# Input layer norm spread over ScalarE, VectorE and GpSimd, with finer waits into the first transposes and matmuls

A Trainium2 kernel in raw Bass, reviewed for correctness before it was run.

## The reference

~~~python
import math
import jax, jax.numpy as jnp
from jax import lax
import numpy as np
D_MODEL = 2048
BATCH = 1
SEQ = 256
DEPTH = 1
CHUNK = 64
N_META = 16
LEFT_PAD = CHUNK - N_META
Q_BLOCK = 128
MLA_HEADS = 16
Q_LORA = 512
KV_LORA = 512
QK_NOPE = 128
QK_ROPE = 64
V_HEAD = 128
MLA_WIDTH = MLA_HEADS * V_HEAD
MLA_SCALE = (QK_NOPE + QK_ROPE) ** -0.5
RET_HEADS = 8
RET_DK = 256
RET_DV = 256
RET_WIDTH = RET_HEADS * RET_DV
ROPE_BASE = 10000.0
IN_SIZES = (Q_LORA, KV_LORA, QK_ROPE, RET_HEADS * RET_DK, RET_HEADS * RET_DK, RET_WIDTH, RET_WIDTH, D_MODEL, D_MODEL)
IN_WIDTH = sum(IN_SIZES)
N_GROUPS = 4
EXPERTS_PER_GROUP = 8
N_EXPERTS = N_GROUPS * EXPERTS_PER_GROUP
TOP_K = 2
D_FF_EXPERT = 512
MOE_BLOCK = 128
ALPHA = (2.0 * DEPTH) ** 0.25
BETA = (8.0 * DEPTH) ** -0.25
LN_EPS = 1e-5
kernel_name = 'hybrid_mla_retention_hmoe_deepnorm'
def layer_norm(x, g, b):
    xf = x.astype(jnp.float32)
    mu = jnp.mean(xf, -1, keepdims=True)
    var = jnp.mean(jnp.square(xf - mu), -1, keepdims=True)
    y = (xf - mu) * lax.rsqrt(var + LN_EPS) * g.astype(jnp.float32) + b.astype(jnp.float32)
    return y.astype(x.dtype)
def rms_norm(x, g):
    xf = x.astype(jnp.float32)
    y = xf * lax.rsqrt(jnp.mean(jnp.square(xf), -1, keepdims=True) + LN_EPS) * g.astype(jnp.float32)
    return y.astype(x.dtype)
def rope_tables(pos, dim):
    inv = ROPE_BASE ** (-jnp.arange(0, dim, 2, dtype=jnp.float32) / dim)
    ang = pos.astype(jnp.float32)[:, None] * inv[None, :]
    return jnp.cos(ang), jnp.sin(ang)
def apply_rope(x, cos, sin):
    xf = x.astype(jnp.float32)
    x1, x2 = jnp.split(xf, 2, axis=-1)
    return jnp.concatenate([x1 * cos - x2 * sin, x2 * cos + x1 * sin], axis=-1).astype(x.dtype)
def split_columns(t, sizes):
    outs, start = [], 0
    for s in sizes:
        outs.append(t[..., start:start + s])
        start += s
    return outs
def mla_branch(c_q, c_kv, k_r, w_uq, w_ukv, cq_g, ckv_g, cos, sin, valid, cid):
    bn, lp, _ = c_q.shape
    q = (rms_norm(c_q, cq_g) @ w_uq).reshape(bn, lp, MLA_HEADS, QK_NOPE + QK_ROPE)
    q_nope = q[..., :QK_NOPE]
    q_rope = apply_rope(q[..., QK_NOPE:], cos[:, None, :], sin[:, None, :])
    kv = (rms_norm(c_kv, ckv_g) @ w_ukv).reshape(bn, lp, MLA_HEADS, QK_NOPE + V_HEAD)
    k_nope, v = kv[..., :QK_NOPE], kv[..., QK_NOPE:]
    k_rope = apply_rope(k_r, cos, sin)
    nb = lp // Q_BLOCK
    def to_blocks(t):
        return t.reshape(bn, nb, Q_BLOCK, *t.shape[2:]).swapaxes(0, 1)
    def attend(args):
        qn, qr, qcid = args
        s = (jnp.einsum('bqhd,bkhd->bhqk', qn, k_nope) + jnp.einsum('bqhd,bkd->bhqk', qr, k_rope)).astype(jnp.float32) * MLA_SCALE
        mask = valid[None, :] & (cid[None, :] <= qcid[:, None])
        s = jnp.where(mask[None, None], s, -1e30)
        p = jax.nn.softmax(s, axis=-1).astype(v.dtype)
        return jnp.einsum('bhqk,bkhd->bqhd', p, v)
    o = lax.map(attend, (to_blocks(q_nope), to_blocks(q_rope), cid.reshape(nb, Q_BLOCK)))
    return o.swapaxes(0, 1).reshape(bn, lp, MLA_WIDTH)
def retention_branch(q, k, v, g, gn_g, cos, sin):
    bn, lp, _ = q.shape
    q = apply_rope(q.reshape(bn, lp, RET_HEADS, RET_DK), cos[:, None, :], sin[:, None, :]).astype(jnp.float32)
    k = apply_rope(k.reshape(bn, lp, RET_HEADS, RET_DK), cos[:, None, :], sin[:, None, :]).astype(jnp.float32) * (RET_DK ** -0.5)
    v = v.reshape(bn, lp, RET_HEADS, RET_DV).astype(jnp.float32)
    log_gamma = jnp.log(1.0 - 2.0 ** (-5.0 - jnp.arange(RET_HEADS, dtype=jnp.float32)))
    j = jnp.arange(CHUNK, dtype=jnp.float32)
    diff = j[:, None] - j[None, :]
    intra = jnp.where(diff[None] >= 0, jnp.exp(jnp.maximum(diff, 0.0)[None] * log_gamma[:, None, None]), 0.0)
    xi = jnp.exp((j + 1.0)[:, None] * log_gamma[None, :])
    zeta = jnp.exp((CHUNK - 1.0 - j)[:, None] * log_gamma[None, :])
    gamma_chunk = jnp.exp(CHUNK * log_gamma)
    nc = lp // CHUNK
    def chunks(t):
        return t.reshape(bn, nc, CHUNK, RET_HEADS, t.shape[-1]).swapaxes(0, 1)
    def step(state, inp):
        qc, kc, vc = inp
        s = jnp.einsum('bnhd,bmhd->bhnm', qc, kc) * intra[None]
        o = jnp.einsum('bhnm,bmhe->bnhe', s, vc) + jnp.einsum('bnhd,bhde->bnhe', qc, state) * xi[None, :, :, None]
        state = state * gamma_chunk[None, :, None, None] + jnp.einsum('bmhd,bmhe->bhde', kc * zeta[None, :, :, None], vc)
        return state, o
    state0 = jnp.zeros((bn, RET_HEADS, RET_DK, RET_DV), jnp.float32)
    _, o = lax.scan(step, state0, (chunks(q), chunks(k), chunks(v)))
    o = o.swapaxes(0, 1).reshape(bn, lp, RET_HEADS, RET_DV)
    mu = jnp.mean(o, -1, keepdims=True)
    var = jnp.mean(jnp.square(o - mu), -1, keepdims=True)
    o = ((o - mu) * lax.rsqrt(var + LN_EPS)).reshape(bn, lp, RET_WIDTH) * gn_g.astype(jnp.float32)
    return (jax.nn.silu(g.astype(jnp.float32)) * o).astype(g.dtype)
def mixer_stage(h, w_in, w_uq, w_ukv, cq_g, ckv_g, ret_gn_g, w_pa, w_pb, w_out):
    bn, length, _ = h.shape
    lp = -(-(LEFT_PAD + length) // Q_BLOCK) * Q_BLOCK
    hp = jnp.pad(h, ((0, 0), (LEFT_PAD, lp - LEFT_PAD - length), (0, 0)))
    proj = hp @ w_in
    c_q, c_kv, k_r, rq, rk, rv, rg, ga, gb = split_columns(proj, IN_SIZES)
    idx = jnp.arange(lp)
    cid = idx // CHUNK
    valid = (idx >= LEFT_PAD) & (idx < LEFT_PAD + length)
    pos = idx - LEFT_PAD
    cos_a, sin_a = rope_tables(pos, QK_ROPE)
    cos_b, sin_b = rope_tables(pos, RET_DK)
    o_a = mla_branch(c_q, c_kv, k_r, w_uq, w_ukv, cq_g, ckv_g, cos_a, sin_a, valid, cid)
    o_b = retention_branch(rq, rk, rv, rg, ret_gn_g, cos_b, sin_b)
    sl = slice(LEFT_PAD, LEFT_PAD + length)
    merged = jax.nn.sigmoid(ga[:, sl]) * (o_a[:, sl] @ w_pa) + jax.nn.sigmoid(gb[:, sl]) * (o_b[:, sl] @ w_pb)
    return merged @ w_out
def grouped_expert_ffn(xf, e_id, w1, w3, w2):
    n_tok, d = xf.shape
    n_assign = e_id.shape[0]
    n_blocks = -(-n_assign // MOE_BLOCK) + N_EXPERTS
    cap = n_blocks * MOE_BLOCK
    order = jnp.argsort(e_id)
    e_sorted = e_id[order]
    counts = jnp.bincount(e_id, length=N_EXPERTS)
    starts = jnp.cumsum(counts) - counts
    padded = (counts + MOE_BLOCK - 1) // MOE_BLOCK * MOE_BLOCK
    p_end = jnp.cumsum(padded)
    p_start = p_end - padded
    slot_sorted = (p_start[e_sorted] + jnp.arange(n_assign) - starts[e_sorted]).astype(jnp.int32)
    slot = jnp.zeros((n_assign,), jnp.int32).at[order].set(slot_sorted)
    tok_of_slot = jnp.full((cap,), n_tok, jnp.int32).at[slot].set(jnp.arange(n_assign, dtype=jnp.int32) // TOP_K)
    x_slots = jnp.concatenate([xf, jnp.zeros((1, d), xf.dtype)], axis=0)[tok_of_slot].reshape(n_blocks, MOE_BLOCK, d)
    blk_e = jnp.minimum(jnp.searchsorted(p_end, jnp.arange(n_blocks) * MOE_BLOCK, side='right'), N_EXPERTS - 1)
    def ffn(args):
        xb, e = args
        return (jax.nn.silu(xb @ w1[e]) * (xb @ w3[e])) @ w2[e]
    y = lax.map(ffn, (x_slots, blk_e)).reshape(cap, d)
    return y[slot]
def hier_moe(h, w_group, b_group, w_expert, b_expert, w1, w3, w2):
    bn, length, d = h.shape
    n_tok = bn * length
    xf = h.reshape(n_tok, d)
    tok = jnp.arange(n_tok)
    g_logits = (xf @ w_group).astype(jnp.float32)
    g_sel = jnp.argmax(g_logits + b_group.astype(jnp.float32), axis=-1)
    g_prob = jax.nn.softmax(g_logits, axis=-1)[tok, g_sel]
    e_logits = (xf @ w_expert).astype(jnp.float32).reshape(n_tok, N_GROUPS, EXPERTS_PER_GROUP)[tok, g_sel]
    e_bias = b_expert.astype(jnp.float32).reshape(N_GROUPS, EXPERTS_PER_GROUP)[g_sel]
    _, e_local = lax.top_k(e_logits + e_bias, TOP_K)
    e_w = jax.nn.softmax(jnp.take_along_axis(e_logits, e_local, axis=-1), axis=-1) * g_prob[:, None]
    e_id = (g_sel[:, None] * EXPERTS_PER_GROUP + e_local).reshape(-1).astype(jnp.int32)
    y = grouped_expert_ffn(xf, e_id, w1, w3, w2)
    out = jnp.einsum('nkd,nk->nd', y.reshape(n_tok, TOP_K, d), e_w.astype(y.dtype))
    return out.reshape(bn, length, d)
def setup_inputs(seed: int = 0) -> dict:
    key = jax.random.key(seed)
    ks = jax.random.split(key, 24)
    f32 = jnp.float32
    def nrm(k, shape, scale):
        return jax.random.normal(k, shape, f32) * scale
    return {
        'x': nrm(ks[0], (BATCH, SEQ, D_MODEL), 1.0),
        'meta': nrm(ks[1], (N_META, D_MODEL), 1.0),
        'ln_in_g': 1.0 + nrm(ks[2], (D_MODEL,), 0.02),
        'ln_in_b': nrm(ks[3], (D_MODEL,), 0.02),
        'w_in': nrm(ks[4], (DEPTH, D_MODEL, IN_WIDTH), D_MODEL ** -0.5),
        'w_uq': nrm(ks[5], (DEPTH, Q_LORA, MLA_HEADS * (QK_NOPE + QK_ROPE)), Q_LORA ** -0.5),
        'w_ukv': nrm(ks[6], (DEPTH, KV_LORA, MLA_HEADS * (QK_NOPE + V_HEAD)), KV_LORA ** -0.5),
        'cq_g': 1.0 + nrm(ks[7], (DEPTH, Q_LORA), 0.02),
        'ckv_g': 1.0 + nrm(ks[8], (DEPTH, KV_LORA), 0.02),
        'ret_gn_g': 1.0 + nrm(ks[9], (DEPTH, RET_WIDTH), 0.02),
        'w_pa': nrm(ks[10], (DEPTH, MLA_WIDTH, D_MODEL), BETA * MLA_WIDTH ** -0.5),
        'w_pb': nrm(ks[11], (DEPTH, RET_WIDTH, D_MODEL), BETA * RET_WIDTH ** -0.5),
        'w_out': nrm(ks[12], (DEPTH, D_MODEL, D_MODEL), BETA * D_MODEL ** -0.5),
        'ln1_g': 1.0 + nrm(ks[13], (DEPTH, D_MODEL), 0.02),
        'ln1_b': nrm(ks[14], (DEPTH, D_MODEL), 0.02),
        'w_group': nrm(ks[15], (DEPTH, D_MODEL, N_GROUPS), D_MODEL ** -0.5),
        'b_group': nrm(ks[16], (DEPTH, N_GROUPS), 0.01),
        'w_expert': nrm(ks[17], (DEPTH, D_MODEL, N_EXPERTS), D_MODEL ** -0.5),
        'b_expert': nrm(ks[18], (DEPTH, N_EXPERTS), 0.01),
        'w1': nrm(ks[19], (DEPTH, N_EXPERTS, D_MODEL, D_FF_EXPERT), D_MODEL ** -0.5),
        'w3': nrm(ks[20], (DEPTH, N_EXPERTS, D_MODEL, D_FF_EXPERT), D_MODEL ** -0.5),
        'w2': nrm(ks[21], (DEPTH, N_EXPERTS, D_FF_EXPERT, D_MODEL), BETA * D_FF_EXPERT ** -0.5),
        'ln2_g': 1.0 + nrm(ks[22], (DEPTH, D_MODEL), 0.02),
        'ln2_b': nrm(ks[23], (DEPTH, D_MODEL), 0.02),
    }
def reference(x, meta, ln_in_g, ln_in_b, w_in, w_uq, w_ukv, cq_g, ckv_g, ret_gn_g, w_pa, w_pb, w_out, ln1_g, ln1_b, w_group, b_group, w_expert, b_expert, w1, w3, w2, ln2_g, ln2_b):
    bn = x.shape[0]
    h = jnp.concatenate([jnp.broadcast_to(meta[None].astype(x.dtype), (bn, N_META, D_MODEL)), x], axis=1)
    h = layer_norm(h, ln_in_g, ln_in_b)
    for l in range(DEPTH):
        mix = mixer_stage(h, w_in[l], w_uq[l], w_ukv[l], cq_g[l], ckv_g[l], ret_gn_g[l], w_pa[l], w_pb[l], w_out[l])
        h = layer_norm(ALPHA * h + mix, ln1_g[l], ln1_b[l])
        ffn = hier_moe(h, w_group[l], b_group[l], w_expert[l], b_expert[l], w1[l], w3[l], w2[l])
        h = layer_norm(ALPHA * h + ffn, ln2_g[l], ln2_b[l])
    return h[:, N_META:]
_drawn_inputs = setup_inputs
def setup_inputs(seed=0):
    import zlib
    import numpy as np
    out = dict(_drawn_inputs(seed))
    spreads = {}
    factors = {'w_uq': 2.671,
     'cq_g': 8.0,
     'ckv_g': 8.0,
     'ret_gn_g': 32.166,
     'b_expert': 16.603,
     'ln2_g': 22.495,
     'ln2_b': 22.981,
     'b_group': 40.806}
    for name, (base, spread) in spreads.items():
        noise = np.random.default_rng([zlib.crc32(name.encode()), seed]).standard_normal(out[name].shape)
        drawn = base * np.exp(spread * noise) if base else spread * noise
        out[name] = __import__('jax').numpy.asarray(drawn.astype(out[name].dtype))
    for name, factor in factors.items():
        out[name] = (out[name] * factor).astype(out[name].dtype)
    return out
~~~

## The kernel before

This version passed the check below.

Parts that the change does not touch are left out, as marked.

~~~python
from contextlib import ExitStack
import concourse.bass as bass
from concourse import mybir
F32 = mybir.dt.float32
F32R = mybir.dt.float32r
I32 = mybir.dt.int32
U32 = mybir.dt.uint32
ALU = mybir.AluOpType
ACT = mybir.ActivationFunctionType
AXX = mybir.AxisListType.X
P = 128
D_MODEL = 2048
KD = D_MODEL // P
N_META = 16
SEQ = 256
TT = SEQ // P
LT = N_META + SEQ
X0, X1 = N_META, N_META + P
EPS = 1e-5
ALPHA = 2.0 ** 0.25
H_MLA, NOPE, ROPE, VH = 16, 128, 64, 128
RANK = 512
KR = RANK // P
MLA_SCALE = (NOPE + ROPE) ** -0.5
MLA_PAIRS = H_MLA // 2
H_RET, DK = 8, 256
RET_PAIRS = H_RET // 2
C_CQ, C_CKV, C_KR = 0, 512, 1024
LAT_BANK, SS_BANK = (0, 4), (6, 5)
C_RQ = C_KR + ROPE
C_RK, C_RV, C_RG = C_RQ + 2048, C_RQ + 4096, C_RQ + 6144
C_GA, C_GB = C_RQ + 8192, C_RQ + 10240
N_GROUPS, PER_GROUP = 4, 8
N_EXP = N_GROUPS * PER_GROUP
FF = 512
KF = FF // P
SLOTS = 64
ROUNDS = SEQ // SLOTS
U = 2048
RING1 = 4
RING2 = 8
HELD = 4
N_CKV = 0
N_CQ = N_CKV + 4
N_KR = N_CQ + 4
N_KV = N_KR + 1
N_Q = N_KV + MLA_PAIRS
N_GA = N_Q + MLA_PAIRS
N_PA = N_GA + 16
N_RET = N_PA + 16
N_GB = N_RET + 16 * RET_PAIRS
N_OUT = N_GB + 32
N_UNITS = N_OUT + 16
# ... lines 54 to 68 left out
def moe_trunk(nc, ins, out):
# ... lines 70 to 78 left out
    def sem(name):
        return ctx.enter_context(nc.semaphore(name))
    with ctx:
# ... lines 82 to 126 left out
        st = place("st", [P, 2, 3 * P], R0 + 6144)
        stm = place("stm", [N_META, 2, SEQ], R0 + 9216)
        sil = place("sil", [P, TT, 512], R0 + 11264)
        onat = place("onat", [P, 2, TT, DK], R0 + 15360)
        obt = place("obt", [P, 2, SEQ], R0 + 19456)
        K0 = 204800
        ident = place("ident", [P, P], K0)
        rot = place("rot", [P, P], K0 + 512)
        ones = place("ones", [P, P], K0 + 1024)
        cos_b = place("cos_b", [P, LT], K0 + 2560)
        sin_b = place("sin_b", [P, LT], K0 + 3648)
        kr = place("kr", [P, LT], K0 + 4736)
        rowmask = place("rowmask", [1, P], K0 + 5824)
        rowmask_r = place("rowmask_r", [1, P], K0 + 5824, F32R)
        ones_r = place("ones_r", [1, 64], 203904, F32R)
        lngb = place("lngb", [P, 2, KD], K0 + 6336)
        lng, lnb = lngb[:, 0, :], lngb[:, 1, :]
        cg = place("cg", [P, 2, KR], K0 + 6464)
        gng = place("gng", [P, KD], K0 + 6496)
        bst = place("bst", [P, 3, 4, 6], K0 + 6560)
        mv = place("mv", [P, 3, 2], K0 + 6848)
        var = place("var", [P, 4], K0 + 6880)
        rstd = place("rstd", [P, 4], K0 + 6912)
        half = place("half", [P, 4], K0 + 6944)
        gst = place("gst", [P, TT, 6], K0 + 6976)
        gmv = place("gmv", [P, 2, TT, 2], K0 + 7040)
        marks = place("marks", [P, 8], K0 + 7808)
        gap = place("gap", [P, 1], K0 + 7072 + 512)
        grow = place("grow", [2 * KD, P], K0 + 7072)
        nmu0 = place("nmu0", [P, TT], K0 + 7776)
        rs0 = place("rs0", [P, TT], K0 + 7840)
        xr = place("xr", [P, TT, D_MODEL], 98304)
        gr = place("gr", [P, 2, D_MODEL], 114688)
        ps = ctx.enter_context(nc.psum_tensor("ps", [P, 8, 512], F32))
        s_const = sem("s_const")
        s_x = [sem(f"s_x{t}") for t in range(TT + 1)]
        s_msk = sem("s_msk")
        s_raw = [sem(f"s_raw{i}") for i in range(RING1)]
        s_wh = sem("s_wh")
        s_wl = sem("s_wl")
        s_wused = sem("s_wused")
        s_half = sem("s_half")
        s_var = sem("s_var")
        s_rstd = sem("s_rstd")
        s_xn = sem("s_xn")
        s_tr = sem("s_tr")
        s_hv = sem("s_hv")
        s_hh = sem("s_hh")
        s_hl = sem("s_hl")
        s_lat = sem("s_lat")
        s_ss = sem("s_ss")
        s_sv = sem("s_sv")
        s_sq = sem("s_sq")
        s_cn = sem("s_cn")
        s_ch = sem("s_ch")
        s_cl = sem("s_cl")
        s_krc = sem("s_krc")
        s_krot = sem("s_krot")
        s_kr = sem("s_kr")
        s_gt0 = sem("s_gt0")
        s_gc0 = sem("s_gc0")
        s_gst = sem("s_gst")
        s_rd = sem("s_rd")
        s_rx = [sem(f"s_rx{j}") for j in range(4)]
        s_dve = sem("s_dve")
        s_qc = sem("s_qc")
        s_kc = sem("s_kc")
# ... lines 194 to 221 left out
        w_pa, w_pb, w_out = ins["w_pa"][0], ins["w_pb"][0], ins["w_out"][0]
        def rows(w, u, c0, width=512):
            return w[512 * u:512 * (u + 1), bass.ds(c0, width)].rearrange("(k p) n -> p k n", p=P)
        def unit_view(t, slot, width=512):
            return t[:, slot, 0:4 * width].rearrange("p (k n) -> p k n", k=4)
        CONSTS = [(ident[:, :], ins["ident"]), (lng[:, :], ins["ln_in_g"]),
# ... lines 228 to 232 left out
        N_CONST = len(CONSTS)
        XR = (10, 22)
        X_SPLIT = [sum(y not in XR for y in range(x)) for x in range(25)]
        PAIRS = N_EXP // 2
        SCRATCH_ROWS = 2 * SEQ
        OUTSIDE = 4 * SCRATCH_ROWS
# ... lines 239 to 293 left out
        gscr = nc.dram_tensor("gscr", (2, D_MODEL), F32).ap()
        yscr = nc.dram_tensor("yscr", (SCRATCH_ROWS, D_MODEL), F32).ap()
# ... lines 296 to 359 left out
        G_AT = (4, 6, 8, 10, 16, 18, 20, 22)
        FIRST_BANK = (7, 6, 5, 4, 3, 2, 7, 6)
        G_FIRST = (8, 9, 10, 11, 16, 18, 20, 22)
        def sync_experts(sp):
            def load(turn, x, src):
# ... lines 365 to 370 left out
                else:
                    if n == RING2:
                        sp.wait_ge(s_h1, TT)
                        sp.wait_ge(s_lg, 1)
                        sp.dma_start(ln2g[:, :], ins["ln2_g"].broadcast_to([P, D_MODEL])).then_inc(s_ln2, 16)
                    done(sp, turn, x - RING2)
                sp.dma_start(unit_view(raw2, slot2(x)) if len(src.shape) == 3 else raw2[:, slot2(x), :],
# ... lines 378 to 405 left out
            for t in range(TT):
                for r in range(2):
                    sp.dma_start(yrow[:, t, r, :], yscr[SEQ * r + P * t:SEQ * r + P * (t + 1), :]).then_inc(s_y[2 * t + r], 16)
            sp.dma_start(ln2b[:, :], ins["ln2_b"].broadcast_to([P, D_MODEL])).then_inc(s_ln2b, 16)
            rows_out = out[0].rearrange("(t p) d -> p t d", p=P)
            for i in range(2 * TT):
# ... lines 412 to 414 left out
            sp.wait_ge(s_res, 16 * 2 * TT)
        def stage_constants(pool):
            pool.wait_ge(s_m, 9)
            for dst, src in ((ln1g[:, :], ins["ln1_g"].broadcast_to([P, D_MODEL])),
                             (ln1b[:, :], ins["ln1_b"].broadcast_to([P, D_MODEL])),
# ... lines 420 to 424 left out
                             (fold[:, :], ins["fold"]), (order[:, :], ins["order"])):
                pool.dma_start(dst, src).then_inc(s_c2, 16)
            for dst, src in ((g1t, ins["ln1_g"]), (b1t, ins["ln1_b"])):
                pool.dma_start(dst[:, :], src.rearrange("a (k p) -> p (a k)", p=P),
                               allow_slow_non_contiguous=True).then_inc(s_c2, 16)
            nc.gpsimd.iota(tokm[:, :], [[P, TT]], -OUTSIDE, 1,
                           allow_small_or_imprecise_dtypes=True).then_inc(s_tok, 1)
        def pool_experts(pool):
            def scatter(filled, par):
                pool.wait_ge(s_h1, TT)
                pool.wait_ge(s_ye[par], filled)
                pool.indirect_dma_start(yscr[:, :], bass.IndirectOffsetOnAxis(dest[0:SLOTS, par:par + 1], 0),
                                        yall[0:SLOTS, par, :], None, bounds_check=SCRATCH_ROWS - 1,
# ... lines 438 to 442 left out
            pairs(1, PAIRS + 1)
            pool.wait_ge(s_nx, 1)
            more = pool.value_load(nxi[0:1, 0:1], min_val=0, max_val=ROUNDS - 1)
            with pool.If(more > 0):
                pairs(PAIRS + 1, PAIRS * (more + 1) + 1)
            for par in range(2):
                pool.wait_ge(s_scat[par], 16 * PAIRS * (more + 1))
            nc.gpsimd.tensor_tensor(marks[:, 5:6], half[:, 0:1], half[:, 0:1], ALU.mult).then_inc(s_all, 1)
        def scalar_experts(act):
            def hi(turn, x):
                if x % 24 in XR:
                    return
# ... lines 455 to 459 left out
                nc.scalar.activation(wh2[:, x % HELD, :], raw2[:, slot2(x), :], ACT.Copy).then_inc(s_wh2, 1)
            def gathered(g, par, q, bank=None):
                act.wait_ge(s_gt, 8 * g + q + 1)
                nc.scalar.activation(xg[:, par, 2 * q:2 * q + 2, :, :],
# ... lines 464 to 472 left out
            def outputs(turn, x, j, par, before_):
                done(act, turn, x)
                need(act, s_scat[par], 16 * before_)
                nc.scalar.activation(yall[0:SLOTS, par, :].rearrange("p (b c) -> p b c", b=4), ps[0:SLOTS, 2:6, :],
                                     ACT.Copy, scale=wsc[0:SLOTS, par:par + 1]).then_inc(s_yc, 1)
            def pair(turn, par, first=False, early=None):
                for x in body(first):
                    k = step(x, first)
# ... lines 481 to 499 left out
                    for q in range(8):
                        if k == (G_FIRST if first else G_AT)[q]:
                            gathered(turn + 1, 1 - par, q)
            def one_round(turn, early=None):
                if not early:
                    for x in range(HELD):
# ... lines 506 to 535 left out
            act.wait_ge(s_acc, 1)
            nc.scalar.activation(yrow[:, 0, 0, :], acc[:, 0, :], ACT.Identity, accum_out=mv[:, 0, 0:1]).then_inc(s_sum, 1)
            act.wait_ge(s_mean, 1)
            nc.scalar.activation(yrow[:, 0, 1, :], acc[:, 0, :], ACT.Square, bias=negmu[:, 0:1],
                                 accum_out=mv[:, 0, 1:2]).then_inc(s_sq2, 1)
        def vector_experts(dve, own):
            for t in range(TT):
                s = nc.vector.bn_aggr(mv[:, t, :], bst[:, t, :, :].rearrange("p a b -> p (a b)"))
            own.after(s)
            nc.vector.tensor_scalar_add(var[:, 0:2], mv[:, 0:2, 1], EPS).then_inc(s_var, 1)
            own.after(nc.vector.tensor_scalar_mul(negmu[:, :], mv[:, 0:2, 0], -1.0))
            dve.wait_ge(s_c2, 16 * 12)
# ... lines 548 to 551 left out
            own.after(s)
            dve.wait_ge(s_rstd, 2 * RET_PAIRS + 4)
            def stream(t):
                nc.vector.scalar_tensor_tensor(mrg[:, t, :], mrg[:, t, :], rstd[:, t:t + 1], ln1b[:, :], ALU.mult,
                                               ALU.add).then_inc(s_h1, 1)
            def stream_rest(t):
                dve.wait_ge(s_xh1, t + 1)
                nc.vector.tensor_tensor(xl1[:, t, :, :], mrg[:, t, :].rearrange("q (p k) -> q k p", k=KD),
                                        xh1[:, t, :, :].bitcast(F32), ALU.subtract).then_inc(s_xl1, 1)
            def lo(turn, x):
                if x % 24 in XR:
                    return
                dve.wait_ge(s_wh2, split_units(turn, x) + 1)
                nc.vector.tensor_tensor(wl2[:, slot2(x), :], raw2[:, slot2(x), :], wh2[:, x % HELD, :].bitcast(F32),
                                        ALU.subtract).then_inc(s_wl2, 1)
            for t in range(TT):
                stream(t)
# ... lines 569 to 577 left out
            G, E = N_GROUPS, N_EXP
# ... lines 579 to 617 left out
            def combine_weights():
                own.after(nc.vector.tensor_reduce(rs[:, 2:4], gl, AXX, ALU.max))
                nc.vector.tensor_tensor(eg[:, :, :], gl, b3(rs[:, 2:4], G), ALU.subtract).then_inc(s_r1, 1)
                dve.wait_ge(s_mxr, 1)
                for k, oh in enumerate((oh1, oh2)):
# ... lines 623 to 625 left out
                nc.vector.tensor_tensor(ex[:, :, 0], rs[:, 10:12], rs[:, 14:16], ALU.subtract)
                nc.vector.tensor_tensor(ex[:, :, 1], rs[:, 12:14], rs[:, 14:16], ALU.subtract).then_inc(s_r1, 1)
                dve.wait_ge(s_mxt, 1)
                own.after(nc.vector.tensor_reduce(nxf[:, 0:1], ps[0:1, 5, 0:P], AXX, ALU.max))
# ... lines 630 to 657 left out
            def hidden(j, par, before_):
# ... lines 659 to 671 left out
                nc.vector.tensor_tensor(hx[:, :, SLOTS:2 * SLOTS], hv[:, :, :], hx[:, :, 0:SLOTS].bitcast(F32),
                                        ALU.subtract).then_inc(s_hxl, 1)
            def output_rest(j, par):
                dve.wait_ge(s_yc, j + 1)
                y = yall[0:SLOTS, par, :].rearrange("p (b c) -> p b c", b=4)
                nc.vector.scalar_tensor_tensor(y, ps[SLOTS:P, 2:6, :], wsc[SLOTS:P, par:par + 1], y, ALU.mult,
                                               ALU.add).then_inc(s_ye[par], 1)
            def pair(turn, p, first=False, early=None):
                for x in body(first):
                    k = step(x, first)
# ... lines 682 to 696 left out
                    if k == 19:
                        output_rest(2 * turn, 0)
            def one_round(turn, early=None):
                if not early:
                    for x in range(HELD):
# ... lines 702 to 735 left out
            dve.wait_ge(s_sum, 1)
            nc.vector.tensor_scalar_mul(negmu[:, 0:1], mv[:, 0, 0:1], -1.0 / D_MODEL).then_inc(s_mean, 1)
            collect(1, 1)
            dve.wait_ge(s_acc, 2)
# ... lines 740 to 745 left out
            dve.wait_ge(s_sq2, 1)
            nc.vector.tensor_scalar(var[:, 0:1], mv[:, 0, 1:2], 1.0 / D_MODEL, EPS, ALU.mult, ALU.add).then_inc(s_var, 1)
            dve.wait_ge(s_ln2, 16)
            for t in range(TT):
                s = nc.vector.scalar_tensor_tensor(acc[:, t, :], acc[:, t, :], negmu[:, t:t + 1], ln2g[:, :],
                                                   ALU.add, ALU.mult)
                if t == 0:
                    fin.after(s)
                    dve.wait_ge(s_ln2b, 16)
                    dve.wait_ge(s_rstd, 2 * RET_PAIRS + 5)
                    for c in range(2):
                        normal(0, c)
# ... lines 758 to 760 left out
        def tensor_experts(pe, turn_stream, logits):
# ... lines 762 to 832 left out
            def pair(turn, par, first=False, early=False):
                for x in body(first):
# ... lines 835 to 850 left out
                    if early and k == 8:
                        pe.wait_ge(s_mxr, 1)
                        nc.tensor.transpose(ps[0:1, 5, 0:P], rs[:, 18:19], ident[:, :]).then_inc(s_mxt, 1)
                    if k == 16 and early:
                        pe.wait_ge(s_nx, 1)
# ... lines 856 to 920 left out
        def _(sp):
            def load(n, turn, dst, src):
                need(sp, s_wused, n - RING1 + 1 + 4 * turn if n >= RING1 or not isinstance(turn, int) or turn else 0)
                sp.dma_start(dst, src).then_inc(s_raw[n % RING1], 16)
            def job(n, turn, w, c0):
                for u in range(4):
                    load(n + u, turn, unit_view(raw1, (n + u) % RING1), rows(w, u, c0))
            sp.dma_start(xme[:, :], ins["meta"]).then_inc(s_x[TT], 16)
            for t in range(TT):
                sp.dma_start(xin[:, t, :], ins["x"][0, P * t:P * (t + 1), :]).then_inc(s_x[t], 16)
            job(N_CKV, 0, w_in, C_CKV)
            sp.wait_ge(s_gc0, 1)
# ... lines 933 to 941 left out
            for g in range(MLA_PAIRS):
# ... lines 943 to 947 left out
                for to, at, width in ((0, 0, head), (head + ROPE, head, NOPE), (head, head + NOPE, ROPE)):
                    sp.dma_start(dst[:, :, to:to + width], src[:, :, at:at + width]).then_inc(s_raw[n % RING1], 16)
            with sp.Fori(1, 4 + 1) as i:
                job(N_GA, i - 1, w_in, C_GA + 512 * i - 512)
# ... lines 952 to 972 left out
        def _(act):
            def hi(n, turn=0):
                landed = 16 * (n // RING1 + 1 + turn + more_loads(n))
                act.wait_ge(s_raw[n % RING1], landed)
# ... lines 977 to 979 left out
            def affine(b):
                act.wait_ge(s_tr, b + 1)
                need(act, s_hl, b - 3)
                nc.scalar.activation(ht_tmp[:, b % 4, :], ps[:, b % 4, 0:LT], ACT.Identity, bias=lnb[:, b:b + 1],
                                     scale=lng[:, b:b + 1]).then_inc(s_hv, 1)
            def latents(j, last):
                act.wait_ge(s_wused, last + 1)
# ... lines 987 to 1002 left out
                nc.scalar.activation(qro[:, 2 * g + 1, :], ps[:, b + 1, 0:SEQ], ACT.Copy).then_inc(s_qc, 1)
                nc.scalar.activation(qn[:, 2 * g:2 * g + 2, :], ps[:, b, :].rearrange("p (a q) -> p a q", a=2),
                                     ACT.Copy).then_inc(s_qc, 1)
            def softmax(h):
                act.wait_ge(s_mx, h + 1)
                need(act, s_pt, h - 1)
                for t, (c0, c1) in enumerate(((0, KT0), (KT0, KT0 + KT1))):
                    e = nc.scalar.activation(prob[:, h % 2, c0:c1], ps[:, 4 + h % 2, c0:c1], ACT.Exp,
                                             bias=amax[:, h % 2, t:t + 1], scale=MLA_SCALE,
                                             accum_out=asum[:, h % 2, t:t + 1])
                e.then_inc(s_ex, 1)
            def transposed(h):
                act.wait_ge(s_pt, h + 1)
                need(act, s_pv, h - 1)
                nc.scalar.activation(pt[:, h % 2, :], ps[:, 4 + h % 2, 0:3 * P], ACT.Copy)
                nc.scalar.activation(ptm[:, h % 2, :], ps[0:N_META, 6 + h % 2, SEQ:2 * SEQ],
                                     ACT.Copy).then_inc(s_ptc, 1)
            def sigmoid_a(c):
                act.wait_ge(s_wused, N_GA + 4 * (c + 1))
                b = 2 * (c % 2)
                nc.scalar.activation(mrg[:, :, 512 * c:512 * (c + 1)], ps[:, b:b + 2, :], ACT.Sigmoid).then_inc(s_g, 1)
            act.wait_ge(s_const, 16 * N_CONST)
            act.wait_ge(s_gt0, 1)
            nc.scalar.activation(grow[:, :], ps[0:2 * KD, 7, 0:P], ACT.Copy).then_inc(s_gc0, 1)
            for b in range(8):
                affine(b)
                if b in (3, 7):
                    hi(b // 4)
            for n in range(N_GA):
                if n == N_CQ:
                    latents(1, N_CQ - 1)
                if n == N_CQ + 1:
                    root(1, 1)
                if n == N_KR:
                    latents(0, N_KR - 1)
                if n == N_KV:
                    act.wait_ge(s_wused, N_KR + 1)
                    nc.scalar.activation(krt[:, :], ps[:, 4, 0:LT], ACT.Copy).then_inc(s_krc, 1)
                    root(0, 2)
                if N_KV < n <= N_Q:
                    key_copy(n - N_KV - 1)
                if n > N_Q:
                    query_copy(n - N_Q - 1)
                hi(n + 2)
                if n < 2:
                    for b in range(4 * n + 8, 4 * n + 12):
                        affine(b)
                if n == 2:
                    nc.scalar.activation(rowmask_r[:, :], rowmask[:, :], ACT.Copy)
# ... lines 1052 to 1068 left out
            def values(g, x):
# ... lines 1070 to 1072 left out
                else:
                    nc.scalar.activation(vnm[:, :], ps[0:N_META, 6, :], ACT.Copy).then_inc(s_vn, 1)
            def ret_gate(g):
                act.wait_ge(s_wused, N_RET + 16 * (g + 1))
# ... lines 1077 to 1113 left out
            for k in range(14):
                hi(N_OUT + k + 2)
            for j in range(4):
                turned(j)
            scalar_experts(act)
        @block.vector
        def _(dve):
            own = Chain(dve, s_dve)
            def lo(n, turn=0):
                dve.wait_ge(s_wh, n + 1 + 4 * turn)
                c = 4 * unit_width(n)
                nc.vector.tensor_tensor(wl[:, n % RING1, 0:c], raw1[:, n % RING1, 0:c],
                                        wh[:, n % RING1, 0:c].bitcast(F32), ALU.subtract).then_inc(s_wl, 1)
            nc.vector.memset(half[:, :], -0.5).then_inc(s_half, 1)
            for c, s in enumerate((s_oa, s_ob, s_g, s_m)):
                nc.vector.memset(marks[:, c:c + 1], 0.0).then_inc(s, 1)
            own.after(nc.vector.memset(var[:, :], 1.0))
            tiles = ((TT, N_META, xme[:, :]), (0, P, xin[:, 0, :]), (1, P, xin[:, 1, :]))
            def moments(t, r, x):
                dve.wait_ge(s_x[t], 16)
                for c in range(4):
                    s = nc.vector.bn_stats(bst[0:r, t, c, :], x[:, 512 * c:512 * (c + 1)])
                own.after(s)
                own.after(nc.vector.bn_aggr(mv[0:r, t, :], bst[0:r, t, :, :].rearrange("p a b -> p (a b)")))
                nc.vector.tensor_scalar_add(var[0:r, t:t + 1], mv[0:r, t, 1:2], EPS).then_inc(s_var, 1)
            def normalise(i, t, r, x):
                dve.wait_ge(s_rstd, i + 1)
                nc.vector.tensor_scalar(x, x, mv[0:r, t, 0:1], rstd[0:r, t:t + 1], ALU.subtract,
                                        ALU.mult).then_inc(s_xn, 1)
            moments(*tiles[0])
            moments(*tiles[1])
            normalise(0, *tiles[0])
            normalise(1, *tiles[1])
            moments(*tiles[2])
            normalise(2, *tiles[2])
            def split_input(b):
                dve.wait_ge(s_hv, b + 1)
                nc.vector.tensor_scalar_mul(hth[:, b, :], ht_tmp[:, b % 4, :], 1.0).then_inc(s_hh, 1)
                dve.wait_ge(s_hh, b + 1)
                nc.vector.tensor_tensor(htl[:, b, :], ht_tmp[:, b % 4, :], hth[:, b, :].bitcast(F32),
                                        ALU.subtract).then_inc(s_hl, 1)
            for b in range(8):
                split_input(b)
                if b in (3, 7):
                    lo(b // 4)
            def mean_square(j, count):
                dve.wait_ge(s_ss, count)
                nc.vector.tensor_scalar(crs[:, j, :], ps[:, SS_BANK[j], 0:LT], 1.0 / RANK, EPS, ALU.mult,
                                        ALU.add).then_inc(s_sv, 1)
            def scale_latents(j, count):
                dve.wait_ge(s_sq, count)
                own.after(nc.vector.reciprocal(crs[:, j, :], crs[:, j, :]))
                for b in range(KR):
                    nc.vector.scalar_tensor_tensor(csq[:, j, b, :], clat[:, j, b, :], cg[:, j, b:b + 1],
                                                   crs[:, j, :], ALU.mult, ALU.mult).then_inc(s_cn, 1)
            def latent_lo(j, count):
                dve.wait_ge(s_ch, count)
                h, l = ((cqh, cql), (ckh, ckl))[j]
                nc.vector.tensor_tensor(l[:, :, :], csq[:, j, :, :], h[:, :, :].bitcast(F32),
                                        ALU.subtract).then_inc(s_cl, 1)
            def rotary_key():
                dve.wait_ge(s_krot, 1)
                own.after(nc.vector.tensor_tensor(krt2[:, :], ps[:, 7, 0:LT], sin_a[:, :], ALU.mult))
                own.after(nc.vector.tensor_tensor(krt[:, :], krt[:, :], cos_a[:, :], ALU.mult))
                nc.vector.tensor_tensor(kr[:, :], krt[:, :], krt2[:, :], ALU.add).then_inc(s_kr, 1)
            def value_copy(g):
                dve.wait_ge(s_wused, N_KV + g + 1)
                b, c = 4 * (g % 2), 2 * VH * g
                nc.vector.tensor_copy(vx[:, :, c:c + 2 * VH], ps[:, b + 2, :].rearrange("p (t c) -> p t c", t=TT))
                nc.vector.tensor_copy(vm[:, c:c + 2 * VH], ps[0:N_META, b + 3, 0:2 * VH]).then_inc(s_vc, 1)
            def rotary_queries(g):
                dve.wait_ge(s_rotd, g + 1)
# ... lines 1186 to 1203 left out
            def store_head(h):
                dve.wait_ge(s_pv, h + 1)
                src = ps[:, 6 + h % 2, 0:SEQ]
                own.after(nc.vector.tensor_scalar_mul(oth[:, h, :], src, 1.0))
                nc.vector.tensor_tensor(otl[:, h, :], src, oth[:, h, :].bitcast(F32), ALU.subtract).then_inc(s_oa, 1)
            def merge_a(c):
                dve.wait_ge(s_wused, N_PA + 4 * (c + 1))
# ... lines 1211 to 1258 left out
            def gates(turn, first=False):
                for k in range(8):
# ... lines 1261 to 1263 left out
                    if k == 7:
                        dve.wait_ge(s_g, 4 + turn + 2)
                        merge_b(turn)
            def rope(dst, banks, width, c0, done):
                x1, x2 = banks
                cb = cos_b[:, c0:LT].unsqueeze(1).broadcast_to([P, 2, width])
# ... lines 1270 to 1298 left out
            def head_norm(g, a):
                dve.wait_ge(s_rstd, 4 + 2 * g + a)
                if a == 0:
                    dve.wait_ge(s_sil, g + 1)
# ... lines 1303 to 1309 left out
            def store_retained(g, a):
# ... lines 1311 to 1318 left out
                nc.vector.tensor_tensor(otl[:, blk, :], obt[:, :, :], oth[:, blk, :].bitcast(F32),
                                        ALU.subtract).then_inc(s_ob, 1)
            def silu(g):
                dve.wait_ge(s_sig, g + 1)
# ... lines 1323 to 1362 left out
            for b in range(KD):
                dve.wait_ge(s_mth, b + 1)
                nc.vector.tensor_tensor(otl[:, b, :], ps[:, b % 8, 0:SEQ], oth[:, b, :].bitcast(F32),
                                        ALU.subtract).then_inc(s_mtl, 1)
            def residual(j):
                dve.wait_ge(s_rx[j], 48)
# ... lines 1369 to 1388 left out
            def router_sums():
                G = N_GROUPS + N_EXP
                dve.wait_ge(s_c2, 16 * 12)
                for c, v in ((1, b1t), (0, g1t)):
                    own.after(nc.vector.tensor_tensor(gwr[:, :, :], wr[:, :, :],
                                                      v[:, :].unsqueeze(2).broadcast_to([P, KD, G]), ALU.mult))
                    m = nc.vector.tensor_reduce(wsum[:, c, :], gwr[:, :, :].rearrange("p k n -> p n k"), AXX, ALU.add)
                    if c:
                        own.after(m)
                m.then_inc(s_ws, 1)
            for k in range(14):
                lo(N_OUT + k + 2)
                if k % 4 == 1:
                    residual(k // 4)
                if k % 4 == 0 and k:
                    copy_out(k // 4 - 1)
                if k == 2:
                    router_sums()
                if k == 6:
                    dve.wait_ge(s_wsp, 1)
                    nc.vector.tensor_copy(wsumb[:, :, :], ps[:, 7, 0:2 * (N_GROUPS + N_EXP)].rearrange(
                        "p (a n) -> p a n", a=2)).then_inc(s_wsc, 1)
            copy_out(3)
            vector_experts(dve, own)
        @block.gpsimd
        def _(pool):
            for dst, src in CONSTS:
                pool.dma_start(dst, src).then_inc(s_const, 16)
            pool.wait_ge(s_half, 1)
            def inverse_roots(count, c0, c1):
                pool.wait_ge(s_var, count)
                nc.gpsimd.tensor_tensor(rstd[:, c0:c1], var[:, c0:c1], half[:, c0:c1], ALU.pow).then_inc(s_rstd, 1)
            inverse_roots(1, TT, TT + 1)
            inverse_roots(2, 0, 1)
            inverse_roots(3, 1, 2)
            with pool.Fori(0, RET_PAIRS) as i:
                inverse_roots(2 * i + 4, 0, 2)
                inverse_roots(2 * i + 5, 2, 4)
            stage_constants(pool)
            inverse_roots(2 * RET_PAIRS + 4, 0, 4)
            pool_experts(pool)
            inverse_roots(2 * RET_PAIRS + 5, 0, 2)
        @block.tensor
        def _(pe):
            def t_unit(n, turn, u, banks, c0=0, width=LT):
                need(pe, s_wl, n + 1 + 4 * turn)
                for k in range(4):
                    for b, (bank, col, opens) in enumerate(banks):
                        c = 512 * k + P * b
                        for j, (w, s) in enumerate(((wh, hth), (wh, htl), (wl, hth))):
                            m = nc.tensor.matmul(ps[:, bank, col:col + width], w[:, n % RING1, c:c + P],
                                                 s[:, 4 * u + k, c0:c0 + width],
                                                 start=opens and u == 0 and k == 0 and j == 0,
                                                 stop=u == 3 and k == 3 and j == 2, skip_group_check=True)
                m.then_inc(s_wused, 1)
            def n_unit(n, turn, u, bank, srcs, c0, between=None):
                sh, sl = srcs
                need(pe, s_wl, n + 1 + 4 * turn)
                for k in range(4):
                    if k and between:
                        between(4 * u + k - 1)
                    for t in range(TT):
                        c = c0 + P * t
                        for j, (s, w) in enumerate(((sh, wh), (sh, wl), (sl, wh))):
                            m = nc.tensor.matmul(ps[:, bank + t, :], s[:, 4 * u + k, c:c + P],
                                                 w[:, n % RING1, 512 * k:512 * (k + 1)],
                                                 start=u == 0 and k == 0 and j == 0,
                                                 stop=u == 3 and k == 3 and j == 2, skip_group_check=True)
                m.then_inc(s_wused, 1)
            def turn_input(b):
                need(pe, s_hv, b - 3)
                nc.tensor.transpose(ps[:, b % 4, 0:X0], xme[:, P * b:P * (b + 1)], ident[0:N_META, 0:N_META])
                for t in range(TT):
                    m = nc.tensor.transpose(ps[:, b % 4, X0 + P * t:X0 + P * (t + 1)],
                                            xin[:, t, P * b:P * (b + 1)], ident[:, :])
                m.then_inc(s_tr, 1)
            def square_sums(j, count):
                pe.wait_ge(s_lat, count)
                for b in range(KR):
                    m = nc.tensor.matmul(ps[:, SS_BANK[j], 0:LT], ones[:, :], csq[:, j, b, :],
                                         start=b == 0, stop=b == KR - 1)
                m.then_inc(s_ss, 1)
            pe.wait_ge(s_const, 16 * N_CONST)
            nc.tensor.transpose(ps[0:2 * KD, 7, 0:P], lngb[:, :, :].rearrange("p a k -> p (a k)"),
                                ident[:, :]).then_inc(s_gt0, 1)
            pe.wait_ge(s_xn, 3)
            for b in range(8):
                turn_input(b)
            for u in range(4):
                if u == 0:
                    pe.wait_ge(s_gc0, 1)
                pe.wait_ge(s_hl, 4 * u + 4)
                t_unit(N_CKV + u, 0, u, [(4 + b, 0, True) for b in range(4)])
                if u < 2:
                    for b in range(4 * u + 8, 4 * u + 12):
                        turn_input(b)
            for u in range(4):
                t_unit(N_CQ + u, 0, u, [(b, 0, True) for b in range(4)])
                if u == 0:
                    square_sums(1, 1)
            pe.wait_ge(s_wl, N_KR + 1)
            for k in range(KD):
                for j, (w, s) in enumerate(((wh, hth), (wh, htl), (wl, hth))):
                    m = nc.tensor.matmul(ps[:, 4, 0:LT], w[:, N_KR % RING1, P * k:P * (k + 1)], s[:, k, :],
                                         start=k == 0 and j == 0, stop=k == KD - 1 and j == 2)
            m.then_inc(s_wused, 1)
            square_sums(0, 2)
            pe.wait_ge(s_krc, 1)
            nc.tensor.matmul(ps[:, 7, 0:LT], rot[:, :], krt[:, :], start=True, stop=True).then_inc(s_krot, 1)
            def keys(g):
                n = N_KV + g
                pe.wait_ge(s_wl, n + 1)
                need(pe, s_kc, g - 1)
                if g == 1:
                    pe.wait_ge(s_sv, 2)
                for a in range(2):
                    for k in range(4):
                        c = 512 * k + 256 * a
                        for j, (w, s) in enumerate(((wh, ckh), (wh, ckl), (wl, ckh))):
                            nc.tensor.matmul(ps[:, 4 * (g % 2) + a, 0:LT], w[:, n % RING1, c:c + NOPE], s[:, k, :],
                                             start=k == 0 and j == 0, stop=k == 3 and j == 2)
# ... lines 1510 to 1619 left out
            def gates(turn, first=False):
# ... lines 1621 to 1633 left out
                for u in range(4):
                    pe.wait_ge(s_ob, 2 * RET_PAIRS + 1 if u == 3 or not first else 2 * RET_PAIRS - 1)
                    n_unit(N_GB + 4 + u, 2 * turn, u, 2, (oth, otl), 0)
            def ret_values(g, x):
# ... lines 1638 to 1722 left out
            for b in range(KD):
# ... lines 1724 to 1727 left out
                m.then_inc(s_mt, 1)
            pe.wait_ge(s_mtl, KD)
            def turn_stream(j):
                pe.wait_ge(s_co, 2 * j + 2)
# ... lines 1732 to 1765 left out
_INS = ['x', 'meta', 'ln_in_g', 'ln_in_b', 'w_in', 'w_uq', 'w_ukv', 'cq_g', 'ckv_g', 'ret_gn_g', 'w_pa', 'w_pb',
        'w_out', 'ln1_g', 'ln1_b', 'w_group', 'b_group', 'w_expert', 'b_expert', 'w1', 'w3', 'w2', 'ln2_g', 'ln2_b']
def tables(np):
# ... lines 1769 to 1776 left out
    out["cos_a"], out["sin_a"] = np.tile(c, (4, 1)), np.tile(s, (4, 1))
# ... lines 1778 to 1801 left out
    out["slots"] = np.tile(np.concatenate([slot, slot])[None], (P, 1))
    out["before"] = np.triu(np.ones((P, P), f), 1)
    out["order"] = np.tile(np.arange(N_EXP, dtype=f)[None], (P, 1))
    out["fold"] = np.concatenate([np.eye(SLOTS, dtype=f)] * 2, 0)
    return out
def kernel(**inputs):
# ... lines 1808 to 1817 left out
    for name, a in given.items():
        a = _np.ascontiguousarray(a)
        arrays[f"in_{name}_dram"] = a
        args[name] = nc.dram_tensor(f"in_{name}_dram", a.shape, _mybir.dt.from_np(a.dtype), kind="ExternalInput").ap()
    out = nc.dram_tensor("out_0_dram", (1, SEQ, D_MODEL), F32, kind="ExternalOutput").ap()
# ... lines 1823 to 1826 left out
~~~

## The change

The opening layer norm is taken partly off VectorE so that TensorE can start earlier. GpSimd forms `-mean * rstd`, and ScalarE normalises the meta rows and the first token tile in place as `x * rstd + nmr`. VectorE normalises the second token tile in two column halves. The first weight split moves ahead of the input splits. TensorE transposes the early tiles first and waits for each input block as its matmuls need it.

~~~diff
--- before.py
+++ after.py
@@ -153,8 +153,10 @@
         marks = place("marks", [P, 8], K0 + 7808)
         gap = place("gap", [P, 1], K0 + 7072 + 512)
         grow = place("grow", [2 * KD, P], K0 + 7072)
         nmu0 = place("nmu0", [P, TT], K0 + 7776)
+        negm = place("negm", [P, TT + 1], K0 + 7872)
+        nmr = place("nmr", [P, TT + 1], K0 + 7904)
         rs0 = place("rs0", [P, TT], K0 + 7840)
         xr = place("xr", [P, TT, D_MODEL], 98304)
         gr = place("gr", [P, 2, D_MODEL], 114688)
         ps = ctx.enter_context(nc.psum_tensor("ps", [P, 8, 512], F32))
@@ -168,8 +170,11 @@
         s_half = sem("s_half")
         s_var = sem("s_var")
         s_rstd = sem("s_rstd")
         s_xn = sem("s_xn")
+        s_nmr = sem("s_nmr")
+        s_xa = sem("s_xa")
+        s_tab = sem("s_tab")
         s_tr = sem("s_tr")
         s_hv = sem("s_hv")
         s_hh = sem("s_hh")
         s_hl = sem("s_hl")
@@ -1020,15 +1025,21 @@
             def sigmoid_a(c):
                 act.wait_ge(s_wused, N_GA + 4 * (c + 1))
                 b = 2 * (c % 2)
                 nc.scalar.activation(mrg[:, :, 512 * c:512 * (c + 1)], ps[:, b:b + 2, :], ACT.Sigmoid).then_inc(s_g, 1)
+            act.wait_ge(s_half, 1)
+            nc.scalar.activation(marks[:, 6:7], half[:, 0:1], ACT.Identity).then_inc(s_tab, 1)
+            for i, (c, r, x) in enumerate(((TT, N_META, xme[:, :]), (0, P, xin[:, 0, :]))):
+                act.wait_ge(s_nmr, i + 1)
+                nc.scalar.activation(x, x, ACT.Identity, bias=nmr[0:r, c:c + 1], scale=rstd[0:r, c:c + 1]).then_inc(s_xa, 1)
+            hi(0)
             act.wait_ge(s_const, 16 * N_CONST)
             act.wait_ge(s_gt0, 1)
             nc.scalar.activation(grow[:, :], ps[0:2 * KD, 7, 0:P], ACT.Copy).then_inc(s_gc0, 1)
             for b in range(8):
                 affine(b)
-                if b in (3, 7):
-                    hi(b // 4)
+                if b == 7:
+                    hi(1)
             for n in range(N_GA):
                 if n == N_CQ:
                     latents(1, N_CQ - 1)
                 if n == N_CQ + 1:
@@ -1134,29 +1145,28 @@
                 for c in range(4):
                     s = nc.vector.bn_stats(bst[0:r, t, c, :], x[:, 512 * c:512 * (c + 1)])
                 own.after(s)
                 own.after(nc.vector.bn_aggr(mv[0:r, t, :], bst[0:r, t, :, :].rearrange("p a b -> p (a b)")))
+                nc.vector.tensor_scalar_mul(negm[0:r, t:t + 1], mv[0:r, t, 0:1], -1.0)
                 nc.vector.tensor_scalar_add(var[0:r, t:t + 1], mv[0:r, t, 1:2], EPS).then_inc(s_var, 1)
-            def normalise(i, t, r, x):
-                dve.wait_ge(s_rstd, i + 1)
-                nc.vector.tensor_scalar(x, x, mv[0:r, t, 0:1], rstd[0:r, t:t + 1], ALU.subtract,
+            for tile in tiles:
+                moments(*tile)
+            dve.wait_ge(s_rstd, 3)
+            for c in range(2):
+                h = slice(D_MODEL // 2 * c, D_MODEL // 2 * (c + 1))
+                nc.vector.tensor_scalar(xin[:, 1, h], xin[:, 1, h], mv[:, 1, 0:1], rstd[:, 1:2], ALU.subtract,
                                         ALU.mult).then_inc(s_xn, 1)
-            moments(*tiles[0])
-            moments(*tiles[1])
-            normalise(0, *tiles[0])
-            normalise(1, *tiles[1])
-            moments(*tiles[2])
-            normalise(2, *tiles[2])
+            lo(0)
             def split_input(b):
                 dve.wait_ge(s_hv, b + 1)
                 nc.vector.tensor_scalar_mul(hth[:, b, :], ht_tmp[:, b % 4, :], 1.0).then_inc(s_hh, 1)
                 dve.wait_ge(s_hh, b + 1)
                 nc.vector.tensor_tensor(htl[:, b, :], ht_tmp[:, b % 4, :], hth[:, b, :].bitcast(F32),
                                         ALU.subtract).then_inc(s_hl, 1)
             for b in range(8):
                 split_input(b)
-                if b in (3, 7):
-                    lo(b // 4)
+                if b == 7:
+                    lo(1)
             def mean_square(j, count):
                 dve.wait_ge(s_ss, count)
                 nc.vector.tensor_scalar(crs[:, j, :], ps[:, SS_BANK[j], 0:LT], 1.0 / RANK, EPS, ALU.mult,
                                         ALU.add).then_inc(s_sv, 1)
@@ -1417,10 +1427,12 @@
             pool.wait_ge(s_half, 1)
             def inverse_roots(count, c0, c1):
                 pool.wait_ge(s_var, count)
                 nc.gpsimd.tensor_tensor(rstd[:, c0:c1], var[:, c0:c1], half[:, c0:c1], ALU.pow).then_inc(s_rstd, 1)
-            inverse_roots(1, TT, TT + 1)
-            inverse_roots(2, 0, 1)
+            for i, c in enumerate((TT, 0)):
+                inverse_roots(i + 1, c, c + 1)
+                pool.wait_ge(s_rstd, i + 1)
+                nc.gpsimd.tensor_tensor(nmr[:, c:c + 1], negm[:, c:c + 1], rstd[:, c:c + 1], ALU.mult).then_inc(s_nmr, 1)
             inverse_roots(3, 1, 2)
             with pool.Fori(0, RET_PAIRS) as i:
                 inverse_roots(2 * i + 4, 0, 2)
                 inverse_roots(2 * i + 5, 2, 4)
@@ -1429,11 +1441,13 @@
             pool_experts(pool)
             inverse_roots(2 * RET_PAIRS + 5, 0, 2)
         @block.tensor
         def _(pe):
-            def t_unit(n, turn, u, banks, c0=0, width=LT):
+            def t_unit(n, turn, u, banks, c0=0, width=LT, ready=None):
                 need(pe, s_wl, n + 1 + 4 * turn)
                 for k in range(4):
+                    if ready is not None:
+                        pe.wait_ge(s_hl, ready + k + 1)
                     for b, (bank, col, opens) in enumerate(banks):
                         c = 512 * k + P * b
                         for j, (w, s) in enumerate(((wh, hth), (wh, htl), (wl, hth))):
                             m = nc.tensor.matmul(ps[:, bank, col:col + width], w[:, n % RING1, c:c + P],
@@ -1455,14 +1469,17 @@
                                                  start=u == 0 and k == 0 and j == 0,
                                                  stop=u == 3 and k == 3 and j == 2, skip_group_check=True)
                 m.then_inc(s_wused, 1)
             def turn_input(b):
+                turn_first(b)
+                turn_second(b)
+            def turn_first(b):
                 need(pe, s_hv, b - 3)
                 nc.tensor.transpose(ps[:, b % 4, 0:X0], xme[:, P * b:P * (b + 1)], ident[0:N_META, 0:N_META])
-                for t in range(TT):
-                    m = nc.tensor.transpose(ps[:, b % 4, X0 + P * t:X0 + P * (t + 1)],
-                                            xin[:, t, P * b:P * (b + 1)], ident[:, :])
-                m.then_inc(s_tr, 1)
+                nc.tensor.transpose(ps[:, b % 4, X0:X1], xin[:, 0, P * b:P * (b + 1)], ident[:, :])
+            def turn_second(b):
+                pe.wait_ge(s_xn, 1 if b < KD // 2 else 2)
+                nc.tensor.transpose(ps[:, b % 4, X1:LT], xin[:, 1, P * b:P * (b + 1)], ident[:, :]).then_inc(s_tr, 1)
             def square_sums(j, count):
                 pe.wait_ge(s_lat, count)
                 for b in range(KR):
                     m = nc.tensor.matmul(ps[:, SS_BANK[j], 0:LT], ones[:, :], csq[:, j, b, :],
@@ -1470,16 +1487,19 @@
                 m.then_inc(s_ss, 1)
             pe.wait_ge(s_const, 16 * N_CONST)
             nc.tensor.transpose(ps[0:2 * KD, 7, 0:P], lngb[:, :, :].rearrange("p a k -> p (a k)"),
                                 ident[:, :]).then_inc(s_gt0, 1)
-            pe.wait_ge(s_xn, 3)
-            for b in range(8):
+            pe.wait_ge(s_xa, 2)
+            for b in range(4):
+                turn_first(b)
+            for b in range(4):
+                turn_second(b)
+            for b in range(4, 8):
                 turn_input(b)
             for u in range(4):
                 if u == 0:
                     pe.wait_ge(s_gc0, 1)
-                pe.wait_ge(s_hl, 4 * u + 4)
-                t_unit(N_CKV + u, 0, u, [(4 + b, 0, True) for b in range(4)])
+                t_unit(N_CKV + u, 0, u, [(4 + b, 0, True) for b in range(4)], ready=4 * u)
                 if u < 2:
                     for b in range(4 * u + 8, 4 * u + 12):
                         turn_input(b)
             for u in range(4):
~~~

## The check

The check is the build for the chip, then a run in the instruction-level simulator with its race detector on. The run must end, and the outputs must be finite and agree with the reference within bounds. The ways it can end:

A. it passes
B. a data race: two accesses to the same memory (SBUF, PSUM or DRAM) that nothing orders, a PSUM bank conflict among them
C. a semaphore race: a wait that different increments can meet, or an increment or clear that is not ordered with a wait and can change what the wait sees
D. deadlock or hang: instructions wait on each other for ever, whether the build finds the cycle, the simulator stops, or the run times out
E. NaN or inf turns up in an output or on the way
F. wrong values: finite, but they differ from the reference by more than the check allows
G. a read of memory that was never written or still holds another tile's data, or an access out of bounds
H. the build refuses the kernel: no space, an operand or instruction that the hardware rules do not allow, or a check of the builder such as low-precision accumulation
I. the chip stops the program with an error

## The review, before the run

**Least trust: `negm` and `nmr`, meta column.**
- `moments` writes `negm[0:r, t:t + 1]`. For the meta tile `r = N_META = 16` and `t = TT = 2`, so only partitions 0–15 of column 2 are written.
- GpSimd then runs `nc.gpsimd.tensor_tensor(nmr[:, c:c + 1], negm[:, c:c + 1], rstd[:, c:c + 1], ALU.mult)` with `c = TT` over all 128 partitions. Nothing shown writes `negm[16:128, 2]` before that. It is a fresh placement at K0+7872, and the change adds no memset.
- The neighbouring operand has the same shape problem and is protected. `own.after(nc.vector.memset(var[:, :], 1.0))` exists so that the 128-partition `inverse_roots` on column `TT` meets 1.0 in the 112 rows that the statistics do not write. `negm` has no such line.
- In the simulator those 112 rows hold NaN, and NaN times a finite `rstd` is NaN in `nmr[16:128, 2]`.
- ScalarE reads only `nmr[0:r, c:c + 1]`, so the final output would stay clean. The fault shows only if operands or results are checked along the way, and the memset of `var` suggests they are.

**Ordering of `nmr`, `rstd` and the in-place x.** Safe.
- `negm` is written before the `var` add that raises `s_var`, on the same in-order engine.
- GpSimd waits on `s_var`, then on its own `s_rstd` (`pool.wait_ge(s_rstd, i + 1)`), before the multiply.
- ScalarE waits for `s_nmr` ≥ 1, then 2. The `bn_stats` reads of x and its input DMA come earlier in that chain.
- Later overwrites of `rstd` columns 0 and 2 wait for `s_var` ≥ 4 and up. VectorE raises those only after following ScalarE through `s_hv`.

**Semaphore counts.** Safe where visible.
- `s_xa`: two increments, and PE waits for 2.
- `s_xn`: now two instead of three. PE waits for 1 when b < 8 (columns below 1024) and 2 otherwise, which matches the halves. An omitted wait for 3 would hang, but none is visible.
- `s_rstd`: still three before the retention loop, so later counts hold.
- `s_tab`: raised and never waited on.
- `s_tr`: one increment per block, in block order.

**PSUM.** Safe.
- Four `turn_first` calls fill columns 0:144 of banks 0–3. Four `turn_second` calls then fill 144:272 and raise `s_tr`.
- Order within each bank is unchanged, and `affine(b)` reads only after `s_tr` ≥ b+1. Reuse from b = 4 on waits for `s_hv` ≥ b−3.
- Bank 7 keeps its `s_gc0` wait before the first unit.

**Deadlock.** None found.
- `hi(0)` needs its raw load and the two ScalarE normalisations, which need only moments and GpSimd.
- `lo(0)` needs `s_wh` ≥ 1, and `split_input(0)` follows it.
- `affine(4)` needs `s_hl` ≥ 1, which then arrives.
- PE block 4 needs `affine(0)`, which depends on blocks already transposed.

**Early weight split.** Safe. The old version wrote `wh` and `wl` slot 0 while xin blocks 8–15 were still to be transposed, so slot 0 cannot alias the inputs.

**t_unit.** `ready=4 * u` waits for `s_hl` ≥ 4u+k+1 before reading block 4u+k. The last wait is 16, so the C_CQ units are covered.

**Space.** `rs0` ends at K0+7848, `negm` covers 7872–7884 and `nmr` covers 7904–7916. The end, 212716, is below about 212,800. No visible tensor overlaps them.

**Numerics.** `x*rstd - mean*rstd` differs from the old form by fp32 rounding only. A flipped expert choice is unlikely.

The unwritten rows are the one suspicion that no line closes. The failure could be named as a read of unwritten memory. As unwritten bytes become NaN, a non-finite value at the GpSimd multiply is the likelier first sign.

A 0.14, B 0.05, C 0.02, D 0.03, E 0.41, F 0.02, G 0.30, H 0.02, I 0.01

Forecast: E.

## The result

The version read memory that it had not written, or went out of bounds.

~~~text
RuntimeError: Attempt to read data for sbuf tensor negm_119 (id: 76) accessed memory that's partially uninitialized
~~~

## The repair

A later version passed the same check. Against the failing version:

~~~diff
--- before.py
+++ after.py
@@ -1132,18 +1132,19 @@
             own = Chain(dve, s_dve)
             def lo(n, turn=0):
                 dve.wait_ge(s_wh, n + 1 + 4 * turn)
                 c = 4 * unit_width(n)
                 nc.vector.tensor_tensor(wl[:, n % RING1, 0:c], raw1[:, n % RING1, 0:c],
                                         wh[:, n % RING1, 0:c].bitcast(F32), ALU.subtract).then_inc(s_wl, 1)
             nc.vector.memset(half[:, :], -0.5).then_inc(s_half, 1)
             for c, s in enumerate((s_oa, s_ob, s_g, s_m)):
                 nc.vector.memset(marks[:, c:c + 1], 0.0).then_inc(s, 1)
+            nc.vector.memset(negm[:, :], 0.0)
             own.after(nc.vector.memset(var[:, :], 1.0))
             tiles = ((TT, N_META, xme[:, :]), (0, P, xin[:, 0, :]), (1, P, xin[:, 1, :]))
             def moments(t, r, x):
                 dve.wait_ge(s_x[t], 16)
                 for c in range(4):
                     s = nc.vector.bn_stats(bst[0:r, t, c, :], x[:, 512 * c:512 * (c + 1)])
                 own.after(s)
                 own.after(nc.vector.bn_aggr(mv[0:r, t, :], bst[0:r, t, :, :].rearrange("p a b -> p (a b)")))
                 nc.vector.tensor_scalar_mul(negm[0:r, t:t + 1], mv[0:r, t, 0:1], -1.0)
~~~

## Why

**The fault.** `negm` has three columns on 128 partitions: `negm = place("negm", [P, TT + 1], K0 + 7872)`. VectorE writes it in `moments` with `nc.vector.tensor_scalar_mul(negm[0:r, t:t + 1], mv[0:r, t, 0:1], -1.0)`. For the meta tile the tuple is `(TT, N_META, xme[:, :])`, so `t` is 2 and `r` is 16. Only partitions 0 to 15 of column 2 are written.

GpSimd reads the whole column: `nc.gpsimd.tensor_tensor(nmr[:, c:c + 1], negm[:, c:c + 1], rstd[:, c:c + 1], ALU.mult)`. The loop is `for i, c in enumerate((TT, 0))`, so its first trip has `c` = 2 and takes in partitions 16 to 127. Those are 112 rows that nothing has written.

`negm` is a name the change introduces, so every use of it by name stands in the diff. There is one write, one read and no initialisation.

**The order of events.**
- VectorE runs `moments` on the meta tile, writes 16 rows of `negm` column 2, then adds `EPS` into `var` and raises `s_var` to 1.
- GpSimd passes `pool.wait_ge(s_var, count)` with count 1 and computes `rstd[:, 2:3]`. Its 128-row read of `var` is sound, because `own.after(nc.vector.memset(var[:, :], 1.0))` filled the rows that the meta statistics do not reach.
- GpSimd passes `pool.wait_ge(s_rstd, i + 1)` and issues the multiply. The simulator refuses the operand: `sbuf tensor negm_119 (id: 76) accessed memory that's partially uninitialized`. "Partially" fits 16 written rows out of 128.

No product is needed for this error. The check falls on the operand read, so the run stops there and does not go on to report a NaN. The second trip has `c` = 0, where `r` = `P` and all 128 rows are written, so it would raise no such error.

**The repair.** The one added line, `nc.vector.memset(negm[:, :], 0.0)`, writes all 128 rows of all three columns at the start of the VectorE block. `moments` later overwrites the rows that matter. Rows 16 to 127 of column 2 stay 0.0, and the multiply gives 0.0 there.

The line stands before the `var` memset, on the same VectorE queue. The `own.after` on that memset, and later the `s_var` increment, therefore come after it. The body of `Chain` is left out above, but the repaired version passed with the race detector on.

The repair makes the read well defined. It changes no value that is used, since ScalarE takes only `nmr[0:r, c:c + 1]`, which for the meta tile is rows 0 to 15. Narrowing the GpSimd multiply to `0:N_META` for column `TT` would also avoid the read (not run).

The rest of the change was left as it was and passed with this single line added: the column halves, `turn_first` and `turn_second`, the `ready` waits in `t_unit`, and the moved `hi(0)` and `lo(0)`. None of it has a part in the fault.

**Not settled.** The message names neither the instruction nor the rows. Both are inferred from the multiply being the only reader of `negm`.

## On a chip

By the code shown, only the checker objects: rows 16 to 127 of `nmr` column 2 would hold a product of leftover SBUF bytes, and the only reader of `nmr` takes rows 0 to 15 of that column. This rests on the code, since every use of `negm` and `nmr` by name is in the diff; no chip run is shown.

## The review in hindsight

The review found the cause exactly: the 16-row write against the 128-row read, the 112 unwritten rows, and the contrast with the memset of `var`. Comparing the row range of the writer with that of the reader decided it. It then chose another letter, E, with G second at 0.30.

The step that went wrong is "As unwritten bytes become NaN, a non-finite value at the GpSimd multiply is the likelier first sign." It took for granted that the simulator would carry the NaN through the multiply and object to the result. An instruction fetches its operands before it has a result, so a check on operand reads fires before a check on results. The review had itself written that the fault shows "if operands or results are checked along the way", and of those two the operand check comes first.

Its own remark that ScalarE reads only `nmr[0:r, c:c + 1]` also pointed away from E. No non-finite value could travel from those rows to an output, which left only `negm` and the intermediate `nmr` for such a check to object to.

Its finding that the other counts and orders were safe agrees with the repaired version, which passed with them unchanged.

## What to carry to other kernels

When a new per-partition scratch tensor is filled by tiles of different heights, compare the partition range of each write with that of each read. A `[0:r]` writer and a `[:]` reader like this multiply need an initialising write or a narrower read, even if the extra rows are never used. An existing memset on a neighbouring operand, like the one on `var`, shows that new companions of that operand need the same care. In this run, where the unwritten operand itself was read, the uninitialised-read error came at that read and no NaN was reported.
